# A change to a kernel

A Trainium2 kernel in Tile. Each change is traced through the code before it is run; then its result is given, and at the end why.

## The inputs

From the reference program:

~~~python
D_MODEL = 1024
BATCH = 1
SEQ = 256
DEPTH = 2
N_EVEN = (DEPTH + 1) // 2
N_ODD = DEPTH // 2
MLSTM_HEADS = 4
MLSTM_HEAD_DIM = 128
MLSTM_W = MLSTM_HEADS * MLSTM_HEAD_DIM
MLSTM_CHUNK = 128
CONV_K = 4
NSA_HEADS = 8
NSA_GROUPS = 2
NSA_HPG = NSA_HEADS // NSA_GROUPS
NSA_HEAD_DIM = 64
NSA_W = NSA_HEADS * NSA_HEAD_DIM
NSA_KV_W = NSA_GROUPS * NSA_HEAD_DIM
CMP_LEN = 32
CMP_STRIDE = 16
CMP_HIDDEN = 128
SEL_BLOCK = 64
SEL_TOPK = 16
WINDOW = 512
Q_BLOCK = 128
ROPE_THETA = 500000.0
ROPE_DIM = NSA_HEAD_DIM // 4
EVEN_MIX_W = MLSTM_W + NSA_W
MLSTM_SPLITS = (MLSTM_W,) * 5 + (MLSTM_HEADS, MLSTM_HEADS)
NSA_SPLITS = (NSA_W,) + (NSA_KV_W,) * 6 + (3 * NSA_HEADS, NSA_W)
MLSTM_COLS = sum(MLSTM_SPLITS)
NSA_COLS = sum(NSA_SPLITS)
EVEN_IN_COLS = MLSTM_COLS + NSA_COLS
HGRN_HEADS = 8
HGRN_HEAD_DIM = 128
HGRN_W = HGRN_HEADS * HGRN_HEAD_DIM
HGRN_CHUNK = 64
ODD_IN_COLS = 4 * HGRN_W
EPS = 1e-6
NEG = -1e30
N_MIXERS = 3
POOL_WINDOWS = (2, 4, 8, 16)
SGU_CHUNK = 128
def setup_inputs(seed=0):
    out = dict(first_inputs(seed))
    for name, value in second_inputs(seed + 1).items():
        if name != "x":
            out[name + "_2"] = value
    return out
def setup_inputs(seed=0):
    import zlib
    import numpy as np
    out = dict(_drawn_inputs(seed))
    spreads = {}
    factors = {'norm_w': 2.876,
     'mlstm_conv_b': 22.182,
     'mlstm_head_norm': 8.0,
     'nsa_q_norm': 8.0,
     'nsa_k_norm': 8.0,
     'cmp_k_pos': 8.0,
     'cmp_v_pos': 3.764,
     'hgrn_head_norm': 20.189,
     'sgu_ln_g_2': 38.056,
     'sgu_ln_b_2': 200.0,
     'sgu_b_s_2': 26.128,
     'od_b_in': 4.008,
     'ada_b_2': 8.0,
     'norm_mix_g_2': 5.767,
     'norm_mlp_g_2': 8.0,
     'pool_w_2': 2.799,
     'pool_scale_2': 8.0}
    for name, (base, spread) in spreads.items():
        noise = np.random.default_rng([zlib.crc32(name.encode()), seed]).standard_normal(out[name].shape)
        drawn = base * np.exp(spread * noise) if base else spread * noise
        out[name] = __import__('jax').numpy.asarray(drawn.astype(out[name].dtype))
    for name, factor in factors.items():
        out[name] = (out[name] * factor).astype(out[name].dtype)
    return out
~~~

## The kernel

This version passes the check below. Parts that the changes do not touch are left out, as marked.

~~~python
from contextlib import ExitStack
import concourse.bass as bass
import concourse.tile as tile
import numpy as np
from concourse import mybir
from concourse._compat import with_exitstack
F32 = mybir.dt.float32
F32R = mybir.dt.float32r
BF16 = mybir.dt.bfloat16
U32 = mybir.dt.uint32
AF = mybir.ActivationFunctionType
ALU = mybir.AluOpType
AX = mybir.AxisListType
PSUM = bass.MemoryType.PSUM
D = 1024
T = 256
KT = 8
DFF = 4096
EPS = 1e-6
NEG = -1e30
EV_TILES = [
    "kc", "vc", "ks", "kw", "nq0", "nq1", "nq2", "nq3", "G", "sv0", "sv1",
# ... lines 23 to 25 left out
LEVELS = (0, 1, 2, 4, 8, 16, 32, 64, 128)
class _Columns:
    def __init__(self, *parts):
        self.at, n = {}, 0
        for name, width in parts:
            self.at[name] = (n, width)
            n += width
        self.n = n
    def of(self, tile_, name):
        a, w = self.at[name]
        return tile_[:, a : a + w]
PRM = _Columns(
    ("ev_b", 35), ("f_bias", 1), ("conv_w", 32), ("conv_b", 8),
    ("m_norm", 4), ("q_norm", 1), ("k_norm", 3), ("ck_pos", 16), ("cv_pos", 16),
    ("od_b", 24), ("lb", 16), ("h_norm", 8), ("ada_b", 96), ("mix_g", 16),
    ("mlp_g", 16), ("pool_s", 8), ("final_g", 8),
    ("ln_g", 8), ("ln_b", 8),
)
CST = _Columns(
    ("ident", 128), ("blk", 128), ("perm", 128), ("cos", 256), ("sin", 256),
    ("mneg", 128), ("nneg", 128), ("cneg", 32), ("valid", 2),
)
CS2 = _Columns(("lvl", 192), ("band", 1536), ("triu", 128))
ROWS = {"v": (0, 512), "sv": (512, 256), "iv": (768, 1024), "b_s": (1792, 1024), "c": (2816, 1024)}
@with_exitstack
def tile_kernel(ctx: ExitStack, tc: tile.TileContext, io: dict, out: bass.AP):
    nc = tc.nc
    V, S, G, PE = nc.vector, nc.scalar, nc.gpsimd, nc.tensor
    count = [0]
    def mk(pool, shape, dtype=F32, tag=None, bufs=None):
        count[0] += 1
        kw = {} if bufs is None else {"bufs": bufs}
        return pool.tile(list(shape), dtype, tag=tag or f"t{count[0]}", name=f"{tag or 't'}_{count[0]}", **kw)
    base = ctx.enter_context(tc.tile_pool(name="base", bufs=1))
    wpool = ctx.enter_context(tc.tile_pool(name="wpool", bufs=1))
    psg = ctx.enter_context(tc.tile_pool(name="psg", bufs=3, space=PSUM))
    psm = ctx.enter_context(tc.tile_pool(name="psm", bufs=2, space=PSUM))
    psa = ctx.enter_context(tc.tile_pool(name="psa", bufs=1, space=PSUM))
    def gbank():
        return mk(psg, [128, 512], F32, "g")
    banks = [0]
    def mbank(i=None):
        if i is None:
            banks[0] ^= 1
            i = banks[0]
        return mk(psm, [128, 512], F32, f"m{i}")
    def after(ins, befores):
        dep = mybir.DependencyInfo(mybir.DependencyClass.NoSync, mybir.DependencyReason.DATA)
        for b in befores:
            tc.add_manual_dep(ins.ins, b.ins.name, dep, reason="order")
        return ins
    cst = mk(base, [128, CST.n], F32, "cst")
    prm = mk(base, [128, PRM.n], F32, "prm")
    norm_w = mk(base, [128, 16], F32, "norm_w")
    xT = mk(base, [128, KT, T], F32, "xT")
    nc.scalar.dma_start(norm_w, io["norm_w"])
    def load_x(k):
        nc.sync.dma_start(xT[:, k : k + 2, :], io["xT"][k // 2].rearrange("p (k t) -> p k t", k=2))
    def P(name, i=None, n=1):
        a, w = PRM.at[name]
        return prm[:, a : a + w] if i is None else prm[:, a + i : a + i + n]
    def C(name):
        return CST.of(cst, name)
    cs2 = mk(base, [128, 192], F32, "cs2")
    lvl = cs2[:, 0:192].rearrange("p (l j) -> p l j", l=6)
    ident = C("ident")
    eps = mk(base, [128, 1], F32, "eps")
    G.memset(eps, EPS)
    lneps = mk(base, [128, 1], F32, "lneps")
    G.memset(lneps, 1e-5)
    ones = mk(base, [128, 128], F32, "ones")
    G.memset(ones, 1.0)
    def warm(n):
        ps = mbank()
        for _ in range(n):
            PE.matmul(ps[:, 0:128], ones, ones, start=True, stop=True)
    ident_bf = mk(base, [128, 128], BF16, "identbf")
    def load_constants():
        nc.sync.dma_start(cst, io["cst"])
        nc.sync.dma_start(cs2, io["cs2"][:, 0:192])
        V.tensor_copy(ident_bf, ident)
    def bcast_rows(pool, name):
        a, n = ROWS[name]
        t = mk(pool, [128, n], F32, f"row_{name}")
        src = io["rows"]
        nc.sync.dma_start(t, bass.AP(tensor=src.tensor, offset=src.offset + a, ap=[[0, 128], [1, n]]))
        return t
    lead = [0]
    def load_raw(src, n=2048):
        raw = mk(wpool, [128, 2048], F32, "raw", bufs=3)
        nc.sync.dma_start(raw[:, :n], src)
        return raw
    def split_w(raw, piece, halves=False):
        hi = mk(wpool, [128, 1024], F32R, "whi", bufs=4)
        lo = mk(wpool, [128, 1024], F32R, "wlo", bufs=4)
        r = raw[:, piece * 1024 : (piece + 1) * 1024]
        with tc.high_priority(offset=lead[0]):
            for c in [slice(0, 1024)] if not halves else [slice(0, 512), slice(512, 1024)]:
                S.copy(hi[:, c], r[:, c])
                V.tensor_sub(lo[:, c], r[:, c], hi[:, c])
        return hi, lo
    class Weights:
        def __init__(self, src):
            self.src, self.raw, self.split = src, {}, {}
        def first(self, c0, c1, src):
            if not self.raw:
                self.raw[0] = mk(wpool, [128, 2048], F32, "raw", bufs=3)
            nc.scalar.dma_start(self.raw[0][:, c0:c1], src)
        def ahead(self, i, n):
            self.split = {i: self.piece(i, n, True)}
        def piece(self, i, n, halves=False):
            if i in self.split:
                return self.split.pop(i)
            c = i // 2
            if c not in self.raw:
                self.raw = {c: load_raw(self.src(c))}
            hi, lo = split_w(self.raw[c], i % 2, halves)
            return [w.rearrange("p (k n) -> p k n", n=n) for w in (hi, lo)]
    def tile_T(ps, w, i, pair):
        wh, wl = w.piece(i, 128)
        mm_T(ps, lambda k: wh[:, k, :], lambda k: wl[:, k, :], pair.hi, pair.lo, range(KT))
    def tiles_tok(w, i, pair, n, evict):
        ps = [gbank()[:, :n] for _ in range(2)]
        m = 1024 // n
        for part in range(KT // m):
            wh, wl = w.piece(i + part, n)
            for tb in range(2):
                ts_ = slice(tb * 128, tb * 128 + 128)
                for j in range(m):
                    k = part * m + j
# ... lines 156 to 161 left out
    def split(hi, lo, full):
        S.copy(hi, full)
        V.tensor_sub(lo, full, hi)
    def mm_T(ps, wh, wl, ah, al, ks, first=True, last=True):
        for i, k in enumerate(ks):
            st = first and i == 0
            sp = last and i == len(ks) - 1
            PE.matmul(ps, wh(k), ah(k), start=st, stop=False)
            PE.matmul(ps, wh(k), al(k), start=False, stop=False)
            PE.matmul(ps, wl(k), ah(k), start=False, stop=sp)
    act = ctx.enter_context(tc.tile_pool(name="act", bufs=4))
    tmp = ctx.enter_context(tc.tile_pool(name="tmp", bufs=2))
    class Pair:
        def __init__(self, extra=0, pool=act):
            self.w, self.parts, self.pool = T + extra, {}, pool
        def part(self, p):
            if p not in self.parts:
                self.parts[p] = [mk(self.pool, [128, 4, T + 2], F32R, t)[:, :, : self.w] for t in ("ahi", "alo")]
            return self.parts[p]
        def hi(self, k):
            return self.part(k // 4)[0][:, k % 4, :]
        def lo(self, k):
            return self.part(k // 4)[1][:, k % 4, :]
        def put(self, k, full):
            split(self.hi(k), self.lo(k), full)
    def rstd_from(ps, scale, r):
        tab[0].activation(r, ps, AF.Ln, bias=eps, scale=scale)
        tab[0].activation(r, r, AF.Exp, scale=-0.5)
    tab = [None]
    class Norm:
        def __init__(self, gain=None, shift=None, two=True):
            self.gain, self.acc, self.ps, self.pair = gain, None, None, None
            if gain is not None:
                self.pair = Pair(0 if shift is None else 2)
            self.shift, self.two = shift, two
        def feed(self, k, i=None):
            self.operand(k)
            self.square(k, i)
# ... lines 200 to 228 left out
        def column(self):
            pt = mbank()
            for tb in range(2):
                PE.transpose(pt[:, tb * 128 : tb * 128 + 128], self.r[:, tb * 128 : tb * 128 + 128], ident)
            c = mk(base, [128, 2], F32, "rcol", bufs=2)
            V.tensor_copy(c, pt[:, 0:256].rearrange("p (b n) -> p b n", b=2)[:, :, 0])
            return c
        def scaled(self, ps):
            t = mk(tmp, [128, T], F32, "nt", bufs=3)
            V.tensor_tensor(t, ps[:, :T], self.r, op=ALU.mult)
            return t
    def out_proj(src, pair, evict, side=0, every=1):
        w = Weights(lambda c: src[c])
        for n in range(8):
            if every and n % every == 0:
                step(side)
            ps = gbank()[:, :T]
            tile_T(ps, w, n, pair)
            evict(n, ps)
    def add_x(norm):
        def f(n, ps):
            V.tensor_tensor(xT[:, n, :], xT[:, n, :], ps, op=ALU.add)
            norm.feed(n)
        return f
    def scaled_add(gate, norm=None):
        def f(n, ps, i=None):
            V.scalar_tensor_tensor(xT[:, n, :], ps, gate[:, n : n + 1], xT[:, n, :], op0=ALU.mult, op1=ALU.add)
            if norm is not None:
                norm.feed(n, i)
        return f
# ... lines 259 to 274 left out
    PACE = ((0, 30), (256, 36), (512, 60), (640, 66), (704, 66), (960, 72))
    def pace(tiles):
        u = done[1]
        done[1] += tiles
        for (u0, s0), (u1, s1) in zip(PACE, PACE[1:]):
            if u0 <= u < u1:
                while done[0] * (u1 - u0) < s0 * (u1 - u0) + (s1 - s0) * (u - u0):
                    step(12)
    def step(upto):
        if done[0] < 6 * upto:
            done[0] += 1
            with tc.high_priority(offset=-50):
                next(side[0])
    def finish(upto):
        while done[0] < 6 * upto:
            step(upto)
    class Table:
        def __init__(self, name, last=None):
            load = tc.keep_in_program_order(S.preload_act_table_set(name))
            self.load = after(load, last.uses if last else [])
            self.uses = [self.load]
        def activation(self, *a, **kw):
            ins = after(S.activation(*a, **kw), [self.load])
            self.uses.append(ins)
            return ins
    GELU = "gelu_and_others"
    EXP_TANH = "exp_and_others"
    EXP_LN, SIG, SILU = "natural_log_exp_and_others", "sigmoid_and_others", "silu_and_others"
    def even_layer(norm, nxt, w):
        with ExitStack() as es:
            ev = es.enter_context(tc.tile_pool(name="ev", bufs=1))
            et = es.enter_context(tc.tile_pool(name="et", bufs=2))
# ... lines 307 to 318 left out
            def tanh(out_, in_, **kw):
                tab[0].activation(out_, in_, AF.Tanh, **kw)
# ... lines 321 to 377 left out
            def run(it, n=1):
                for _ in range(n):
                    next(it)
                    if early:
                        step(2)
            nout = mk(ev, [128, 4, T], F32, "nout")
            mout = mk(ev, [128, 4, T], F32, "num")
            early = []
            columns(EV_TILES[:6])
# ... lines 387 to 394 left out
            columns(EV_TILES[6:11])
            ns = nsa(ev, et, nqk, sv, gsb, cpair, nout)
            ml = mlstm(ev, et, qk, v, gsb, mout, tanh)
            run(ns)
            run(ml)
            tab[0] = Table(EXP_TANH, tab[0])
            th = mk(wpool, [128, 1024], F32, "araw", bufs=2)
            tanh(th, crow, scale=0.5)
            V.scalar_tensor_tensor(crow, th, 1.0, crow, op0=ALU.add, op1=ALU.mult)
            V.tensor_scalar(crow, crow, 0.5, None, op0=ALU.mult)
# ... lines 405 to 425 left out
    def mlstm(ev, et, qk, v, gsb, num, tanh):
        H = 4
        mneg_bf = mk(ev, [128, 128], BF16, "mnegbf")
        V.tensor_copy(mneg_bf, C("mneg"))
        u = mk(et, [4, T], F32, "w1", bufs=4)
        f = gsb[32:36, :]
        S.activation(u, f, AF.Abs)
        tab[0].activation(u, u, AF.Exp, scale=-1.0)
        tab[0].activation(u, u, AF.Ln, bias=1.0)
        V.scalar_tensor_tensor(u, f, 0.0, u, op0=ALU.min, op1=ALU.subtract)
        bc = mk(ev, [4, T], F32, "bcum")
        V.tensor_tensor_scan(bc, u, u, 0.0, ALU.add, ALU.bypass)
        a = gsb[0:4, :]
        V.tensor_tensor(a, a, bc, op=ALU.subtract)
        mr = mk(ev, [4, T], F32, "mrow")
        V.tensor_tensor_scan(mr, a, a, 0.0, ALU.max, ALU.bypass)
        V.scalar_tensor_tensor(bc, bc, -1.0, mr, op0=ALU.mult, op1=ALU.subtract)
        V.tensor_scalar(bc, bc, 41.0, None, op0=ALU.min)
        V.tensor_scalar(mr, mr, -1.0, None, op0=ALU.mult)
        rows = mk(ev, [128, 640], F32R, "rows")
        G.memset(rows.bitcast(U32), 0)
        for c, r in ((slice(0, 256), mr), (slice(256, 384), mr[:, 128:256]), (slice(384, 640), bc)):
            S.copy(rows[0:4, c], r)
            V.tensor_sub(rows[32:36, c], r, rows[0:4, c])
        two = mk(ev, [128, H], F32R, "two")
        V.tensor_tensor(two, ident[:, 0:4], ident[:, 32:36], op=ALU.add)
        acol = mk(ev, [128, 2, H], F32, "acol")
        pt = mbank(1)
        for sb in range(2):
            PE.transpose(pt[:, sb * H : sb * H + H], a[:, sb * 128 : sb * 128 + 128], ident[0:4, 0:4])
        V.tensor_copy(acol, pt[:, : 2 * H].rearrange("p (s h) -> p s h", s=2))
        yield
        t4 = mk(ev, [128, H, T], F32, "cpt4")
        for h in range(H):
            for x in (qk[:, h, :], qk[:, 4 + h, :]):
                th = mk(et, [128, T], F32, "w1", bufs=4)
                tanh(th, x, scale=0.5)
                V.scalar_tensor_tensor(x, th, 1.0, x, op0=ALU.add, op1=ALU.mult)
            sel = two[:, h : h + 1].to_broadcast([128, 128])
            pb = mbank(1)
            PE.matmul(pb[:, 0:384], sel, rows[:, 0:384], start=True, stop=False, skip_group_check=True)
            diag = pb.rearrange("p (s t) -> p s t", s=2)[:, :, 0:128]
            PE.matmul(diag, ident_bf, mneg_bf[:, None, :].to_broadcast([128, 2, 128]), start=False, stop=True, skip_group_check=True)
            e = mk(et, [128, 384], F32, "mE")
            S.activation(e[:, 0:256], pb[:, 0:256], AF.Exp, bias=acol[:, 0, h : h + 1])
            S.activation(e[:, 256:384], pb[:, 256:384], AF.Exp, bias=acol[:, 1, h : h + 1])
            ps = mbank(1)
            kT, qT = qk[:, 4 + h, :], qk[:, h, :]
            PE.matmul(ps[:, 0:256], kT[:, 0:128], qT, start=True, stop=True)
            PE.matmul(ps[:, 256:384], kT[:, 128:256], qT[:, 128:256], start=True, stop=True)
            p = e
            V.scalar_tensor_tensor(p, ps[:, 0:384], 0.25 * 128.0 ** -0.5, e, op0=ALU.mult, op1=ALU.mult)
            po = mbank(1)
            hs = slice(h * 128, h * 128 + 128)
            PE.matmul(po[:, 0:256], v[:, 0, hs], p[:, 0:256], start=True, stop=False)
            PE.matmul(po[:, 128:256], v[:, 1, hs], p[:, 256:384], start=False, stop=True)
            PE.matmul(po[:, 256:512], ones, p[:, 0:256], start=True, stop=False)
            PE.matmul(po[:, 384:512], ones, p[:, 256:384], start=False, stop=True)
            pm = mbank(1)
            PE.matmul(pm[:, 0:T], sel, rows[:, 384:640], start=True, stop=True)
            e2 = mk(et, [128, T], F32, "w1", bufs=4)
            S.activation(e2, pm[:, 0:T], AF.Exp, scale=2.0)
            d2 = mk(et, [128, T], F32, "w1", bufs=4)
            S.activation(d2, po[:, 256:512], AF.Square)
            V.tensor_tensor(d2, e2, d2, op=ALU.max)
            S.copy(num[:, h, :], po[:, 0:256])
            sq = mk(et, [128, T], F32, "w1", bufs=4)
            S.activation(sq, po[:, 0:256], AF.Square, scale=128.0 ** -0.5)
            pn = mbank(1)
            PE.matmul(pn[:, 0:T], ones, sq, start=True, stop=True)
            V.scalar_tensor_tensor(t4[:, h, :], d2, EPS, pn[:, 0:T], op0=ALU.mult, op1=ALU.add)
            yield
        tab[0].activation(t4, t4, AF.Ln)
        tab[0].activation(t4, t4, AF.Exp, scale=-0.5)
        for h in range(H):
            V.scalar_tensor_tensor(num[:, h, :], num[:, h, :], P("m_norm", h), t4[:, h, :], op0=ALU.mult, op1=ALU.mult)
        yield
    def nsa(ev, et, nqk, sv, gsb, cpair, nout):
        nneg_bf = mk(ev, [128, 128], BF16, "nnegbf")
        V.tensor_copy(nneg_bf, C("nneg"))
        cneg_bf = mk(ev, [128, 2, 16], BF16, "cnegbf")
        V.tensor_copy(cneg_bf, C("cneg").rearrange("p (b n) -> p b n", b=2))
        blk, perm = C("blk"), C("perm")
        def norm_rope(x, n, gains, cosv, sinv, w):
            sq = mk(ev, [128, n, w], F32, "A", bufs=2)
            S.activation(sq, x, AF.Square)
            r = mk(ev, [128, n, w], F32, "A", bufs=2)
            step = max(1, 512 // w)
            for i in range(0, n, step):
                m = min(step, n - i)
                ps = mbank(0)
                PE.matmul(ps[:, : m * w], blk, sq[:, i : i + m, :].rearrange("p a b -> p (a b)"), start=True, stop=True)
                tab[0].activation(r[:, i : i + m, :].rearrange("p a b -> p (a b)"), ps[:, : m * w], AF.Ln, bias=eps, scale=1.0 / 64)
            S.activation(r, r, AF.Exp, scale=-0.5)
            for i in range(n):
                V.scalar_tensor_tensor(x[:, i, :], x[:, i, :], gains(i), r[:, i, :], op0=ALU.mult, op1=ALU.mult)
            for i in range(0, n, step):
                m = min(step, n - i)
                ps = mbank(0)
                PE.matmul(ps[:, : m * w], perm, x[:, i : i + m, :].rearrange("p a b -> p (a b)"), start=True, stop=True)
                V.tensor_tensor(sq[:, i : i + m, :], ps[:, : m * w].rearrange("p (a b) -> p a b", b=w),
                                sinv[:, None, :].to_broadcast([128, m, w]), op=ALU.mult)
            V.tensor_tensor(x, x, cosv[:, None, :].to_broadcast([128, n, w]), op=ALU.mult)
            V.tensor_tensor(x, x, sq, op=ALU.add)
        hid = mk(ev, [128, 2, 2, 16], F32, "hid")
        psh = mbank()
        for c, nm in enumerate(("ck", "cv")):
            w1 = load_raw(io[nm + "_w1"])
            X = mk(et, [128, 16, 2, 16], F32, "cX", bufs=1)
            G.memset(X, 0.0)
            for g in range(2):
                pos = P(nm + "_pos")
                for hf in range(2):
                    p0 = 64 * hf
                    b1 = cpair[p0 : p0 + 64, c, g, 1:2]
                    vw = bass.AP(tensor=b1.tensor, offset=b1.offset, ap=[list(b1.ap[0]), [2, 16], [16, 15]])
                    V.tensor_tensor(X[p0 : p0 + 64, :, g, 0:15], vw, pos[p0 : p0 + 64, :, None].to_broadcast([64, 16, 15]), op=ALU.add)
            for i in range(16):
                p0 = 32 * (i % 4)
                PE.matmul(psh[p0 : p0 + 32, c * 128 : c * 128 + 128], X[:, i, :, :].rearrange("p g n -> p (g n)"), w1[:, i * 128 : (i + 1) * 128],
                          start=i < 4, stop=i > 11, tile_position=(0, p0))
        hp4 = mk(et, [128, 256], F32, "w1", bufs=4)
        S.copy(hp4, psh[:, 0:256])
        psh = mbank()
        for c in range(2):
            PE.matmul(psh[:, c * 32 : c * 32 + 32], hp4[:, c * 128 : c * 128 + 128], lvl[:, 0, :], start=True, stop=True)
# ... lines 552 to 554 left out
        V.tensor_tensor(u_, x_, x_, op=ALU.mult)
        V.tensor_scalar(u_, u_, 0.044715, 1.0, op0=ALU.mult, op1=ALU.add)
        V.tensor_tensor(u_, u_, x_, op=ALU.mult)
        V.tensor_scalar(u_, u_, -50.0, None, op0=ALU.max)
        S.activation(u_, u_, AF.Exp, scale=-2.0 * (2.0 / np.pi) ** 0.5)
        V.tensor_scalar(u_, u_, 1.0, None, op0=ALU.add)
        V.reciprocal(u_, u_)
        V.tensor_tensor(hid.rearrange("p c g n -> p (c g n)"), x_, u_, op=ALU.mult)
        qg = mk(ev, [128, 1], F32, "qgain")
        S.mul(qg, P("q_norm"), 0.125)
        gains = lambda i: qg if i < 4 else P("k_norm", i - 3)
        for i0, m in ((4, 2), (0, 4)):
            norm_rope(nqk[:, i0 : i0 + m, :], m, lambda i: gains(i0 + i), C("cos"), C("sin"), T)
        kblk = mk(ev, [128, 2, 2, T], F32, "kblk")
        G.memset(kblk, 0.0)
        for g in range(2):
            S.copy(kblk[64 * g : 64 * g + 64, g, :, :], nqk[64 * g : 64 * g + 64, 4:6, :])
        w2 = mk(ev, [128, 128], F32, "cw2")
        nc.sync.dma_start(w2, io["c_w2"])
        kcmp = mk(ev, [128, 1, 15], F32, "kcmp")
        ps = mbank(0)
        for g in range(2):
            PE.matmul(ps[64 * g : 64 * g + 64, 0:15], w2[:, 0:64], hid[:, 0, g, 0:15], start=True, stop=True)
        V.tensor_copy(kcmp[:, 0, :], ps[:, 0:15])
        norm_rope(kcmp, 1, lambda i: P("k_norm", 0), C("cos")[:, 31:256:16], C("sin")[:, 31:256:16], 15)
        kcb = mk(ev, [128, 2, 15], F32, "kcb")
        G.memset(kcb, 0.0)
        for g in range(2):
            S.copy(kcb[64 * g : 64 * g + 64, g, :], kcmp[64 * g : 64 * g + 64, 0, :])
        hid4 = mk(et, [128, 2, 4, 32], F32, "w1", bufs=4)
        G.memset(hid4, 0.0)
        V.tensor_copy(hid4[:, :, :, 0:16], hid[:, 1, :, None, :].to_broadcast([128, 2, 4, 16]))
        vcp = mk(ev, [128, 2, 4, 64], F32, "vcp")
        G.memset(vcp, 0.0)
        ps = mbank(0)
        for g in range(2):
            PE.matmul(ps[:, g * 64 : g * 64 + 64], hid4[:, g, :, :].rearrange("p r n -> p (r n)"), w2[:, 64:128], start=True, stop=True)
        for r in range(4):
            S.copy(vcp[32 * r : 32 * r + 32, :, r, :], ps[32 * r : 32 * r + 32, 0:128].rearrange("p (g e) -> p g e", g=2))
        gtok = mk(ev, [128, 2, 24], F32, "gtok")
        pt = mbank(0)
        for tb in range(2):
            PE.transpose(pt[:, tb * 128 : tb * 128 + 128], gsb[:, tb * 128 : tb * 128 + 128], ident)
        V.tensor_scalar(gtok, pt[:, 0:256].rearrange("p (b n) -> p b n", b=2)[:, :, 64:88], -80.0, None, op0=ALU.max)
        S.activation(gtok, gtok, AF.Exp, scale=-1.0)
        V.tensor_scalar(gtok, gtok, 1.0, None, op0=ALU.add)
        V.reciprocal(gtok, gtok)
        valid = C("valid")
        for tb in range(2):
            gc = gtok[:, tb, :].rearrange("p (h b) -> p h b", b=3)[:, :, 0]
            V.tensor_scalar(gc, gc, valid[:, tb : tb + 1], None, op0=ALU.mult)
        yield
        for qb in range(2):
            n = 128 * (qb + 1)
            qs = slice(qb * 128, qb * 128 + 128)
            nmx = mk(et, [128, 4, 2, 2], F32, "nnmx")
            sm = mk(et, [128, 4, 2, 2], F32, "nsm")
            mxc = mk(et, [128, 8], F32, "nmxc")
            smc = mk(et, [128, 8], F32, "nsmc")
            gate = gtok[:, qb, :].rearrange("p (g j b) -> p j g b", g=2, b=3)
            pc = mbank(0)
            pcv = pc[:, 0:128].rearrange("p (h n) -> p h n", h=8)[:, :, 0:15]
            PE.matmul(pcv, ident_bf, cneg_bf[:, qb, None, 0:15].to_broadcast([128, 8, 15]), start=True, stop=False, skip_group_check=True)
            for j in range(4):
                PE.matmul(pcv[:, j::4, :], nqk[:, j, qs], kcb, start=False, stop=True, skip_group_check=True)
            V.tensor_reduce(mxc, pcv, axis=AX.X, op=ALU.max)
            ec = mk(et, [128, 2, 4, 32], F32, "nEc")
            G.memset(ec, 0.0)
            ecv = ec.rearrange("p g r n -> p (g r) n")[:, :, 0:15]
            V.tensor_tensor(ecv, pcv, mxc[:, :, None].to_broadcast([128, 8, 15]), op=ALU.subtract)
            S.activation(ecv, ecv, AF.Exp)
            V.tensor_reduce(smc, ecv, axis=AX.X, op=ALU.add)
            V.reciprocal(smc, smc)
            V.tensor_tensor(smc.rearrange("p (g j) -> p j g", g=2), smc.rearrange("p (g j) -> p j g", g=2), gate[:, :, :, 0], op=ALU.mult)
            V.tensor_tensor(ecv, ecv, smc[:, :, None].to_broadcast([128, 8, 15]), op=ALU.mult)
            pt = mbank(0)
            for g in range(2):
                PE.transpose(pt[:, g * 128 : g * 128 + 128], ec[:, g, :, :].rearrange("p r n -> p (r n)"), ident)
            ptc = mk(et, [128, 2, 128], F32, "nPtc")
            S.copy(ptc, pt[:, 0:256].rearrange("p (g q) -> p g q", g=2))
            po = mk(psa, [128, 512], F32, "long")
            pov = po.rearrange("p (j q) -> p j q", j=4)
            for j in range(4):
                E = mk(ev, [128, 2, 2, n], F32, "A", bufs=2)
                for g in range(2):
                    ps = mbank(0)
                    pv = ps[:, 0 : 2 * n].rearrange("p (b n) -> p b n", b=2)
                    PE.matmul(pv, nqk[:, j, qs], kblk[:, g, :, 0:n], start=True, stop=False)
                    PE.matmul(pv[:, :, n - 128 : n], ident_bf, nneg_bf[:, None, :].to_broadcast([128, 2, 128]), start=False, stop=True)
                    V.tensor_reduce(nmx[:, j, g, :], pv, axis=AX.X, op=ALU.max, negate=True)
                    for b in range(2):
                        S.activation(E[:, g, b, :], pv[:, b, :], AF.Exp, bias=nmx[:, j, g, b : b + 1],
                                     accum_out=sm[:, j, g, b : b + 1])
                V.reciprocal(sm[:, j], sm[:, j])
                V.tensor_tensor(sm[:, j], sm[:, j], gate[:, j, :, 1:3], op=ALU.mult)
                for g in range(2):
                    for b in range(2):
                        x, r = E[:, g, b, :], sm[:, j, g, b : b + 1]
                        if g:
                            V.tensor_scalar(x, x, r, None, op0=ALU.mult)
                        else:
                            S.mul(x, x, r)
                    pt = mbank(0)
                    nb = qb + 1
                    for b in range(2):
                        for i in range(nb):
                            o = (b * nb + i) * 128
                            PE.transpose(pt[:, o : o + 128], E[:, g, b, i * 128 : i * 128 + 128], ident)
                    pT = mk(et, [128, 2, nb, 128], F32, "nPT")
                    S.copy(pT.rearrange("p b i q -> p (b i q)"), pt[:, 0 : 2 * n])
                    dst = pov[64 * g : 64 * g + 64, j, :]
                    for b in range(2):
                        for i in range(nb):
                            vv = sv[:, i, b * 128 + 64 * g : b * 128 + 64 * g + 64]
                            PE.matmul(dst, vv, pT[:, b, i, :], start=b == 0 and i == 0, stop=False, skip_group_check=True)
                    PE.matmul(dst, vcp[:, g, j, :], ptc[:, g, :], start=False, stop=True, skip_group_check=True)
                if j < 3:
                    yield
            S.copy(nout[:, :, qs], pov)
            yield
    def hgrn_layer(norm, nxt):
        with ExitStack() as es:
            hp = es.enter_context(tc.tile_pool(name="hp", bufs=1))
            ht = es.enter_context(tc.tile_pool(name="ht", bufs=2))
            lg = P("lb").rearrange("p (r k) -> p r k", r=2)
            lb = mk(hp, [128, 8], F32, "lb")
            omlb = mk(hp, [128, 8], F32, "omlb")
            e = mk(hp, [128, 2, 8], F32, "lbe")
            V.tensor_tensor(lb, lg[:, 0, :], lg[:, 1, :], op=ALU.max)
            V.tensor_tensor(e, lg, lb[:, None, :].to_broadcast([128, 2, 8]), op=ALU.subtract)
            S.activation(e, e, AF.Exp)
            V.tensor_tensor(omlb, e[:, 0, :], e[:, 1, :], op=ALU.add)
            V.reciprocal(omlb, omlb)
            V.tensor_tensor(lb, e[:, 0, :], omlb, op=ALU.mult)
            V.tensor_tensor(omlb, e[:, 1, :], omlb, op=ALU.mult)
            V.tensor_scalar(omlb, lb, -1.0, 1.0, op0=ALU.mult, op1=ALU.add)
            nb = mk(hp, [128, 8], F32, "nfb")
            V.tensor_scalar(nb, P("od_b", 0, 8), -1.0, None, op0=ALU.mult)
            row_iv = bcast_rows(hp, "iv")
            pair = norm.pair
            y = Pair()
            rcol = norm.column()
            tot = mk(hp, [128, 8, T], F32, "hf")
# ... lines 698 to 702 left out
            def col(part, h, fn):
                ps = gbank()[:, :T]
                if part == 3 or h < 4:
                    step(5)
                tile_T(ps, w, part * 8 + h, pair)
                fn(h, ps)
            def ev_f(h, ps):
                t = norm.scaled(ps)
                tab[0].activation(tot[:, h, :], t, AF.Sigmoid, bias=P("od_b", h))
                tab[0].activation(kk[:, h, :], t, AF.Sigmoid, bias=nb[:, h : h + 1], scale=-1.0)
                S.activation(tot[:, h, :], tot[:, h, :], AF.Identity, scale=omlb[:, h : h + 1], bias=lb[:, h : h + 1])
                S.mul(kk[:, h, :], kk[:, h, :], omlb[:, h : h + 1])
            def silu(out, t, b):
                tab[0].activation(out, t, AF.Silu, bias=b)
            def ev_q(h, ps):
                silu(qq[:, h, :], norm.scaled(ps), P("od_b", 8 + h))
            def ev_z(h, ps):
                silu(z[:, h, :], norm.scaled(ps), P("od_b", 16 + h))
                S.mul(z[:, h, :], z[:, h, :], P("h_norm", h))
            def iv_cols(h0):
                step(5)
                step(5)
                c0 = h0 * 128
                tiles_tok(w, 8 + h0, pair, 512, lambda tb, ps: V.scalar_tensor_tensor(
                    iv[:, tb, c0 : c0 + 512], ps, rcol[:, tb : tb + 1], row_iv[:, c0 : c0 + 512], op0=ALU.mult, op1=ALU.add))
            def levels(h0, AT):
                hs = slice(h0, h0 + 4)
                G.memset(AT, 0.0)
                diag = AT.rearrange("p h (x j) -> p h x j", j=128)[:, :, 0::2, :]
                AC = mk(ht, [128, 8, 32], F32, "hAC")
                q4, k4, f4 = [a[:, hs, :].rearrange("p h t -> p (h t)") for a in (qq, kk, tot)]
                def pair_mm(out, p0, s0, j0, n):
                    PE.matmul(out, k4[:, s0 : s0 + n], q4[:, j0 : j0 + n], start=True, stop=True, tile_position=(0, p0))
                tt = f4
                for li, L in enumerate(LEVELS):
                    yield
                    ps = mbank()
                    if L <= 16:
                        pv = ps[:, 0:256].rearrange("p (a j) -> p a j", a=8)
                        for a in range(8):
                            for b in range(4):
                                p0 = 32 * b
                                pair_mm(pv[p0 : p0 + 32, a, :], p0, a * 128 + p0, a * 128 + p0, 32)
                        mask = lvl[:, li, None, :].to_broadcast([128, 8, 32])
                        if L == 0:
                            V.tensor_tensor(AC, pv, mask, op=ALU.mult)
                        else:
                            V.copy_predicated(AC, mask.bitcast(U32), pv)
                        if L == 16:
                            for b in range(4):
                                p = slice(32 * b, 32 * b + 32)
                                (S.copy if b % 2 else V.tensor_copy)(diag[p, :, :, p], AC[p].rearrange("p (h c) j -> p h c j", c=2))
                    elif L == 32:
                        pv = ps[:, 0:256].rearrange("p (a j) -> p a j", a=8)
                        for a in range(8):
                            for p0 in (0, 64):
                                pair_mm(pv[p0 : p0 + 32, a, :], p0, a * 128 + p0, a * 128 + p0 + 32, 32)
                        for p0 in (0, 64):
                            p = slice(p0, p0 + 32)
                            S.copy(diag[p, :, :, p0 + 32 : p0 + 64], pv[p].rearrange("p (h c) j -> p h c j", c=2))
                    elif L == 64:
                        pv = ps[0:64].rearrange("p (a j) -> p a j", a=8)
                        for a in range(8):
                            pair_mm(pv[:, a, :], 0, a * 128, a * 128 + 64, 64)
                        S.copy(diag[0:64, :, :, 64:128], pv.rearrange("p (h c) j -> p h c j", c=2))
                    else:
                        pv = ps.rearrange("p (h j) -> p h j", h=4)
                        for i in range(4):
                            pair_mm(pv[:, i, :], 0, i * 256, i * 256 + 128, 128)
                        S.copy(AT[:, :, 128:256], pv)
                        break
                    if L == 0:
# ... lines 775 to 782 left out
                    if L < 64:
                        tt = mk(ht, [128, 512], F32, "htot")[:, 0:nb]
                        V.tensor_tensor(tt, tv[:, :, 0], tv[:, :, 1], op=ALU.mult)
            def values(h0, AT):
                for i0 in (0, 2):
                    sq = mk(ht, [128, 512], F32, "hsq")
                    for i in (i0, i0 + 1):
                        h = h0 + i
                        po = mbank()[:, :T]
                        PE.matmul(po, iv[:, 0, h * 128 : h * 128 + 128], AT[:, i, 0:256], start=True, stop=False)
                        PE.matmul(po[:, 128:256], iv[:, 1, h * 128 : h * 128 + 128], AT[:, i, 256:384], start=False, stop=True)
                        c = (i - i0) * T
                        S.activation(sq[:, c : c + T], po, AF.Square)
                        V.tensor_tensor(z[:, h, :], z[:, h, :], po, op=ALU.mult)
                    ps = mbank()
                    PE.matmul(ps, ones, sq, start=True, stop=True)
                    tab[0].activation(sq, ps, AF.Ln, bias=eps, scale=1.0 / 128)
                    tab[0].activation(sq, sq, AF.Exp, scale=-0.5)
                    for i in (i0, i0 + 1):
                        c, zh = (i - i0) * T, z[:, h0 + i, :]
                        V.tensor_tensor(zh, zh, sq[:, c : c + T], op=ALU.mult)
                        y.put(h0 + i, zh)
            def f_q(h0):
                tab[0] = Table(SIG, tab[0])
                for h in range(h0, h0 + 4):
                    yield col(0, h, ev_f)
                tab[0] = Table(SILU, tab[0])
                for h in range(h0, h0 + 4):
                    yield col(2, h, ev_q)
# ... lines 812 to 826 left out
    def pool_layer(band, mod, norm, nxt):
        with ExitStack() as es:
            pp = es.enter_context(tc.tile_pool(name="pp", bufs=1))
# ... lines 830 to 870 left out
    def mlp(layer, mod, norm, nxt):
        with ExitStack() as es:
            mp = es.enter_context(tc.tile_pool(name="mp", bufs=1))
# ... lines 874 to 920 left out
    def sgu_consts(sp):
        triu = mk(sp, [128, 128], F32, "triu")
        nc.scalar.dma_start(triu, CS2.of(io["cs2"], "triu"))
        ws = mk(sp, [128, 8, 128], F32, "ws")
        nc.scalar.dma_start(ws, io["sgu_w_s"])
        row_s = bcast_rows(sp, "b_s").rearrange("p (h t) -> p h t", h=8)
        return triu, ws, row_s
    def sgu_prepare(triu, ws, row_s):
        V.tensor_tensor(ws, ws, triu[:, None, :].to_broadcast([128, 8, 128]), op=ALU.mult)
        for h in range(0, 8, 4):
            ps = mbank()
            PE.matmul(ps, ones, ws[:, h : h + 4, :].rearrange("p h t -> p (h t)"), start=True, stop=True)
            for i in range(h, h + 4):
                V.scalar_tensor_tensor(row_s[:, i, :], ps[:, (i - h) * 128 : (i - h + 1) * 128], P("ln_b", i), row_s[:, i, :], op0=ALU.mult, op1=ALU.add)
    def sgu_layer(consts, mod, gains, norm, nxt):
        with ExitStack() as es:
            sp = es.enter_context(tc.tile_pool(name="sp", bufs=1))
            st_ = es.enter_context(tc.tile_pool(name="st", bufs=2))
# ... lines 939 to 941 left out
            w = Weights(lambda c: io["sgu_w_in"][c])
            def gelu_tile(dst, n):
                pace(8)
                ps = gbank()[:, : norm.pair.w]
                tile_T(ps, w, n, norm.pair)
                t = norm.scaled(ps)
                b = mk(tmp, [128, 1], F32, "nb", bufs=3)
                V.tensor_copy(b, ps[:, T : T + 1])
                tab[0].activation(dst, t, AF.Gelu, bias=b)
# ... lines 951 to 1009 left out
    with ExitStack() as es:
        bp = es.enter_context(tc.tile_pool(name="bp", bufs=1))
# ... lines 1012 to 1018 left out
    consts = sgu_consts(ctx.enter_context(tc.tile_pool(name="sc", bufs=1)))
# ... lines 1020 to 1087 left out
def _take(a, cols):
    cols = np.asarray(cols)
    got = np.take(a, np.maximum(cols, 0), axis=-1)
    got[..., cols < 0] = 0
    return got
def _pieces(w, k, n):
    K, N = w.shape
    a = w.reshape(K // (128 * k), k, 128, N // n, n).transpose(3, 0, 2, 1, 4)
    return a.reshape(-1, 128, k * n)
def _paired(*pieces):
    p = np.concatenate(pieces)
    return np.ascontiguousarray(p.reshape(-1, 2, 128, 1024).transpose(0, 2, 1, 3)).reshape(-1, 128, 2048)
# ... lines 1100 to 1104 left out
    tiles = _ev_columns()
    tok = ("v0", "v1", "v2", "v3", "sv0", "sv1")
    w, ps = g["ev_w_in"][0], []
# ... lines 1108 to 1129 left out
    for nm, src in (("ck", "cmp_k"), ("cv", "cmp_v")):
        a[nm + "_w1"] = np.ascontiguousarray(g[src + "_w1"][0].reshape(16, 128, 128).transpose(1, 0, 2)).reshape(128, 2048)
    a["c_w2"] = np.concatenate([g["cmp_k_w2"][0], g["cmp_v_w2"][0]], 1)
    def per_part(v):
        v = np.asarray(v).reshape(-1, 128)
        return v.T
# ... lines 1136 to 1171 left out
def kernel(**inputs):
# ... lines 1173 to 1177 left out
    for name, a in packed.items():
        arrays[f"in_{name}_dram"] = a
        io[name] = nc.dram_tensor(f"in_{name}_dram", a.shape, mybir.dt.from_np(a.dtype), kind="ExternalInput").ap()
    out = nc.dram_tensor("out_0_dram", (128, KT, T), F32, kind="ExternalOutput").ap()
# ... lines 1182 to 1187 left out
~~~

## The check

Each version is built for the chip and then run in the instruction-level simulator with its race detector on. The run must end, and the outputs must be finite and agree with the reference within bounds. A version can fail by a data race, a semaphore race, a deadlock, NaN or inf, wrong values, a read of memory that it has not written, or a refusal by the build. The simulator fills memory that was never written with NaN and refuses most reads of bytes that still belong to an earlier tile. Tile gives a tile its slot at its first write; tiles of one tag take their slots in the order in which the code first writes them, while other ready work may be reordered; a deadlock over slots is found when the kernel is built. The race detector takes semaphore waits and drains, with what follows from them, as order. Queue order serves between TensorE's matmuls and transposes, except in the row-tile case below; on another engine it does not order a compute instruction's write after an earlier compute instruction's read, whatever the distance. It also counts as data races, when nothing orders them, two engines on one PSUM bank and 32-partition quadrant, reads included; two matmuls from different row tiles of one tiling mode into one bank and quadrant; and two Pool instructions in which different Q7 cores both read or both write the same 16 partitions, the cores being counted from each operand's start partition. A wait on an engine's compute instruction covers its earlier compute instructions. Most reads of SBUF or PSUM bytes last written under another tensor's name are refused, padding included.

## Change 1, to the kernel above

~~~diff
--- before.py
+++ after.py
@@ -59,16 +59,16 @@
     base = ctx.enter_context(tc.tile_pool(name="base", bufs=1))
     wpool = ctx.enter_context(tc.tile_pool(name="wpool", bufs=1))
     psg = ctx.enter_context(tc.tile_pool(name="psg", bufs=3, space=PSUM))
-    psm = ctx.enter_context(tc.tile_pool(name="psm", bufs=2, space=PSUM))
+    psm = ctx.enter_context(tc.tile_pool(name="psm", bufs=3, space=PSUM))
     psa = ctx.enter_context(tc.tile_pool(name="psa", bufs=1, space=PSUM))
     def gbank():
         return mk(psg, [128, 512], F32, "g")
     banks = [0]
     def mbank(i=None):
         if i is None:
-            banks[0] ^= 1
-            i = banks[0]
-        return mk(psm, [128, 512], F32, f"m{i}")
+            banks[0] = (banks[0] + 1) % 4
+            i = int(banks[0] == 3)
+        return mk(psm, [128, 512], F32, f"m{i}", bufs=1 if i else 3)
     def after(ins, befores):
         dep = mybir.DependencyInfo(mybir.DependencyClass.NoSync, mybir.DependencyReason.DATA)
         for b in befores:
@@ -481,16 +481,16 @@
             PE.matmul(po[:, 128:256], v[:, 1, hs], p[:, 256:384], start=False, stop=True)
             PE.matmul(po[:, 256:512], ones, p[:, 0:256], start=True, stop=False)
             PE.matmul(po[:, 384:512], ones, p[:, 256:384], start=False, stop=True)
+            d2 = mk(et, [128, T], F32, "w1", bufs=4)
+            S.activation(d2, po[:, 256:512], AF.Square)
+            S.copy(num[:, h, :], po[:, 0:256])
+            sq = mk(et, [128, T], F32, "w1", bufs=4)
+            S.activation(sq, po[:, 0:256], AF.Square, scale=128.0 ** -0.5)
             pm = mbank(1)
             PE.matmul(pm[:, 0:T], sel, rows[:, 384:640], start=True, stop=True)
             e2 = mk(et, [128, T], F32, "w1", bufs=4)
             S.activation(e2, pm[:, 0:T], AF.Exp, scale=2.0)
-            d2 = mk(et, [128, T], F32, "w1", bufs=4)
-            S.activation(d2, po[:, 256:512], AF.Square)
             V.tensor_tensor(d2, e2, d2, op=ALU.max)
-            S.copy(num[:, h, :], po[:, 0:256])
-            sq = mk(et, [128, T], F32, "w1", bufs=4)
-            S.activation(sq, po[:, 0:256], AF.Square, scale=128.0 ** -0.5)
             pn = mbank(1)
             PE.matmul(pn[:, 0:T], ones, sq, start=True, stop=True)
             V.scalar_tensor_tensor(t4[:, h, :], d2, EPS, pn[:, 0:T], op0=ALU.mult, op1=ALU.add)
@@ -604,49 +604,61 @@
             gc = gtok[:, tb, :].rearrange("p (h b) -> p h b", b=3)[:, :, 0]
             V.tensor_scalar(gc, gc, valid[:, tb : tb + 1], None, op0=ALU.mult)
         yield
-        for qb in range(2):
-            n = 128 * (qb + 1)
-            qs = slice(qb * 128, qb * 128 + 128)
-            nmx = mk(et, [128, 4, 2, 2], F32, "nnmx")
-            sm = mk(et, [128, 4, 2, 2], F32, "nsm")
-            mxc = mk(et, [128, 8], F32, "nmxc")
-            smc = mk(et, [128, 8], F32, "nsmc")
-            gate = gtok[:, qb, :].rearrange("p (g j b) -> p j g b", g=2, b=3)
-            pc = mbank(0)
-            pcv = pc[:, 0:128].rearrange("p (h n) -> p h n", h=8)[:, :, 0:15]
-            PE.matmul(pcv, ident_bf, cneg_bf[:, qb, None, 0:15].to_broadcast([128, 8, 15]), start=True, stop=False, skip_group_check=True)
-            for j in range(4):
-                PE.matmul(pcv[:, j::4, :], nqk[:, j, qs], kcb, start=False, stop=True, skip_group_check=True)
-            V.tensor_reduce(mxc, pcv, axis=AX.X, op=ALU.max)
-            ec = mk(et, [128, 2, 4, 32], F32, "nEc")
-            G.memset(ec, 0.0)
-            ecv = ec.rearrange("p g r n -> p (g r) n")[:, :, 0:15]
-            V.tensor_tensor(ecv, pcv, mxc[:, :, None].to_broadcast([128, 8, 15]), op=ALU.subtract)
-            S.activation(ecv, ecv, AF.Exp)
-            V.tensor_reduce(smc, ecv, axis=AX.X, op=ALU.add)
-            V.reciprocal(smc, smc)
-            V.tensor_tensor(smc.rearrange("p (g j) -> p j g", g=2), smc.rearrange("p (g j) -> p j g", g=2), gate[:, :, :, 0], op=ALU.mult)
-            V.tensor_tensor(ecv, ecv, smc[:, :, None].to_broadcast([128, 8, 15]), op=ALU.mult)
-            pt = mbank(0)
-            for g in range(2):
-                PE.transpose(pt[:, g * 128 : g * 128 + 128], ec[:, g, :, :].rearrange("p r n -> p (r n)"), ident)
-            ptc = mk(et, [128, 2, 128], F32, "nPtc")
-            S.copy(ptc, pt[:, 0:256].rearrange("p (g q) -> p g q", g=2))
-            po = mk(psa, [128, 512], F32, "long")
-            pov = po.rearrange("p (j q) -> p j q", j=4)
-            for j in range(4):
-                E = mk(ev, [128, 2, 2, n], F32, "A", bufs=2)
-                for g in range(2):
+        class Half:
+            def __init__(self, qb):
+                self.qb, self.n, self.qs = qb, 128 * (qb + 1), slice(qb * 128, qb * 128 + 128)
+                self.nmx = mk(et, [128, 4, 2, 2], F32, "nnmx")
+                self.sm = mk(et, [128, 4, 2, 2], F32, "nsm")
+                self.gate = gtok[:, qb, :].rearrange("p (g j b) -> p j g b", g=2, b=3)
+                self.E = {}
+            def compressed(self):
+                qb, qs, gate = self.qb, self.qs, self.gate
+                mxc = mk(et, [128, 8], F32, "nmxc")
+                smc = mk(et, [128, 8], F32, "nsmc")
+                pc = mbank(0)
+                pcv = pc[:, 0:128].rearrange("p (h n) -> p h n", h=8)[:, :, 0:15]
+                PE.matmul(pcv, ident_bf, cneg_bf[:, qb, None, 0:15].to_broadcast([128, 8, 15]), start=True, stop=False, skip_group_check=True)
+                for j in range(4):
+                    PE.matmul(pcv[:, j::4, :], nqk[:, j, qs], kcb, start=False, stop=True, skip_group_check=True)
+                V.tensor_reduce(mxc, pcv, axis=AX.X, op=ALU.max)
+                ec = mk(et, [128, 2, 4, 32], F32, "nEc")
+                G.memset(ec, 0.0)
+                ecv = ec.rearrange("p g r n -> p (g r) n")[:, :, 0:15]
+                V.tensor_tensor(ecv, pcv, mxc[:, :, None].to_broadcast([128, 8, 15]), op=ALU.subtract)
+                S.activation(ecv, ecv, AF.Exp)
+                V.tensor_reduce(smc, ecv, axis=AX.X, op=ALU.add)
+                V.reciprocal(smc, smc)
+                V.tensor_tensor(smc.rearrange("p (g j) -> p j g", g=2), smc.rearrange("p (g j) -> p j g", g=2), gate[:, :, :, 0], op=ALU.mult)
+                V.tensor_tensor(ecv, ecv, smc[:, :, None].to_broadcast([128, 8, 15]), op=ALU.mult)
+                self.ec = ec
+            def scores(self, j):
+                n, qs = self.n, self.qs
+                E = self.E[j] = mk(ev, [128, 2, 2, n], F32, "A", bufs=2)
+                m = 2 if n == 128 else 1
+                for g in range(0, 2, m):
                     ps = mbank(0)
-                    pv = ps[:, 0 : 2 * n].rearrange("p (b n) -> p b n", b=2)
-                    PE.matmul(pv, nqk[:, j, qs], kblk[:, g, :, 0:n], start=True, stop=False)
-                    PE.matmul(pv[:, :, n - 128 : n], ident_bf, nneg_bf[:, None, :].to_broadcast([128, 2, 128]), start=False, stop=True)
-                    V.tensor_reduce(nmx[:, j, g, :], pv, axis=AX.X, op=ALU.max, negate=True)
-                    for b in range(2):
-                        S.activation(E[:, g, b, :], pv[:, b, :], AF.Exp, bias=nmx[:, j, g, b : b + 1],
-                                     accum_out=sm[:, j, g, b : b + 1])
+                    pv = ps.rearrange("p (b n) -> p b n", n=n)
+                    PE.matmul(pv, nqk[:, j, qs], kblk[:, g : g + m, :, 0:n].rearrange("p g b n -> p (g b) n"), start=True, stop=False)
+                    PE.matmul(pv[:, :, n - 128 : n], ident_bf, nneg_bf[:, None, :].to_broadcast([128, 2 * m, 128]), start=False, stop=True)
+                    gb = slice(2 * g, 2 * g + 2 * m)
+                    nm, sm = [a[:, j].rearrange("p g b -> p (g b)") for a in (self.nmx, self.sm)]
+                    V.tensor_reduce(nm[:, gb], pv, axis=AX.X, op=ALU.max, negate=True)
+                    e = E.rearrange("p g b n -> p (g b) n")
+                    for i in range(2 * m):
+                        c = 2 * g + i
+                        S.activation(e[:, c, :], pv[:, i, :], AF.Exp, bias=nm[:, c : c + 1], accum_out=sm[:, c : c + 1])
+            def values(self, j):
+                n, sm, nb, E = self.n, self.sm, self.qb + 1, self.E.pop(j)
+                if j == 0:
+                    pt = mbank(0)
+                    for g in range(2):
+                        PE.transpose(pt[:, g * 128 : g * 128 + 128], self.ec[:, g, :, :].rearrange("p r n -> p (r n)"), ident)
+                    self.ptc = mk(et, [128, 2, 128], F32, "nPtc")
+                    S.copy(self.ptc, pt[:, 0:256].rearrange("p (g q) -> p g q", g=2))
+                    self.po = mk(psa, [128, 512], F32, "long")
+                pov = self.po.rearrange("p (j q) -> p j q", j=4)
                 V.reciprocal(sm[:, j], sm[:, j])
-                V.tensor_tensor(sm[:, j], sm[:, j], gate[:, j, :, 1:3], op=ALU.mult)
+                V.tensor_tensor(sm[:, j], sm[:, j], self.gate[:, j, :, 1:3], op=ALU.mult)
                 for g in range(2):
                     for b in range(2):
                         x, r = E[:, g, b, :], sm[:, j, g, b : b + 1]
@@ -654,23 +666,32 @@
                             V.tensor_scalar(x, x, r, None, op0=ALU.mult)
                         else:
                             S.mul(x, x, r)
+                pTs, m = [], 2 if n == 128 else 1
+                for g in range(0, 2, m):
                     pt = mbank(0)
-                    nb = qb + 1
-                    for b in range(2):
-                        for i in range(nb):
-                            o = (b * nb + i) * 128
-                            PE.transpose(pt[:, o : o + 128], E[:, g, b, i * 128 : i * 128 + 128], ident)
-                    pT = mk(et, [128, 2, nb, 128], F32, "nPT")
-                    S.copy(pT.rearrange("p b i q -> p (b i q)"), pt[:, 0 : 2 * n])
+                    x = E[:, g : g + m].rearrange("p g b (i s) -> p (g b i) s", s=128)
+                    for i in range(4):
+                        PE.transpose(pt[:, i * 128 : i * 128 + 128], x[:, i, :], ident)
+                    pT = mk(et, [128, m, 2, nb, 128], F32, "nPT")
+                    S.copy(pT.rearrange("p g b i q -> p (g b i q)"), pt)
+                    pTs += [pT[:, i] for i in range(m)]
+                for g in range(2):
                     dst = pov[64 * g : 64 * g + 64, j, :]
                     for b in range(2):
                         for i in range(nb):
                             vv = sv[:, i, b * 128 + 64 * g : b * 128 + 64 * g + 64]
-                            PE.matmul(dst, vv, pT[:, b, i, :], start=b == 0 and i == 0, stop=False, skip_group_check=True)
-                    PE.matmul(dst, vcp[:, g, j, :], ptc[:, g, :], start=False, stop=True, skip_group_check=True)
-                if j < 3:
-                    yield
-            S.copy(nout[:, :, qs], pov)
+                            PE.matmul(dst, vv, pTs[g][:, b, i, :], start=b == 0 and i == 0, stop=False, skip_group_check=True)
+                    PE.matmul(dst, vcp[:, g, j, :], self.ptc[:, g, :], start=False, stop=True, skip_group_check=True)
+                if j == 3:
+                    S.copy(nout[:, :, self.qs], pov)
+        halves = [Half(0), Half(1)]
+        todo = [(h, j) for h in halves for j in range(4)]
+        for i, (h, j) in enumerate(todo):
+            for h2, j2 in todo[: 2] if i == 0 else todo[i + 1 : i + 2]:
+                if j2 == 0:
+                    h2.compressed()
+                h2.scores(j2)
+            h.values(j)
             yield
     def hgrn_layer(norm, nxt):
         with ExitStack() as es:
~~~

### Trace

**1. The diff, hunk by hunk.**
- Pool line: the default `bufs` of `psm` goes from 2 to 3.
- `mbank`: the counter now runs mod 4. Tag `m0` gets 3 buffers and tag `m1` gets 1.
- `mlstm`: the three readers of `po` move ahead of `pm`. The order of the `w1` tiles becomes `d2`, `sq`, `e2`.
- `nsa`, second part: a class `Half` with `compressed`, `scores` and `values`. It touches tags `nnmx`, `nsm`, `nmxc`, `nsmc`, `nEc`, `A`, `nPtc`, `nPT`, `m0` and `long`.
- `nsa` end: a software-pipelined loop over 8 (half, j) pairs, with one yield each.

**2. PSUM space.** Before: `g` 3 + `m0` 2 + `m1` 2 + `long` 1 = 8 banks. After: 3 + 3 + 1 + 1 = 8. Both tags are always made through `bufs=1 if i else 3`, so the new default of 3 applies to neither. The Trainium skill gives 8 banks of 2 KiB per partition, so this fits exactly.

**3. The anonymous `mbank()` sequence.** The counter goes 1, 2, 3, 0, which gives `m0, m0, m1, m0`. Any four consecutive anonymous calls ask for three `m0` and one `m1`, and that is what exists. `int(banks[0] == 3)` is a plain 0 or 1.

**4. Can `m1` with one buffer deadlock in `mlstm`?** The check here is that each `m1` tile has all its accessors in the code before the next `m1` tile's first write.
- Setup `pt`: two transposes, then `V.tensor_copy(acol, ...)`, then the yield. Closed.
- Head 0: `pb` is read by the two `S.activation(e[...])`, and only then is `ps` written. `ps` is read by `V.scalar_tensor_tensor(p, ps...)`, and only then is `po` written.
- `po` is read by `d2`, by `S.copy(num...)` and by `sq`, all now before `PE.matmul(pm...)`. In the old order `d2` came after `pm`, so one buffer would have hung there; the move removes that.
- `pm` is read by `e2` before `pn`. `pn` is read by the `t4` line before the yield.
- Heads 1 to 3 repeat this, and no `m1` tile crosses a yield.

**5. The `w1` rotation, 4 buffers.** A head writes `th`, `th`, `d2`, `sq`, `e2`. `e2` needs the first `th` released; its reader is the `V.scalar_tensor_tensor(x, th...)` at the head's start. The next head's first `th` can take the slot of the second `th`, and its second that of `e2` or `sq`; `d2`'s last reader is the `t4` line, also before the yield. `V.tensor_tensor(d2, e2, d2, op=ALU.max)` comes after both writers. No cycle.

**6. Anonymous users with one `m1`.** `column`, `levels`, `values` (hgrn) and `sgu_prepare` each consume a bank before they take another. In hgrn `values`, `po` is read by Square and by the `z` multiply before the next `mbank()`; `levels` yields before it takes `ps`, not while it holds it in the printed lines. The two `psh` tiles in `nsa` are consecutive; the first is emptied by `S.copy(hp4, ...)` before the second is written. `Norm`'s bodies, `ada`, `mlp`, `pool_layer` and `sgu_layer` are left out; whether one of them holds an `m1` bank across a yield cannot be read here.

**7. The pipelined loop by hand.** `todo` is (0,0)…(0,3),(1,0)…(1,3).
- i=0: `todo[:2]` gives compressed(0), scores(0,0), scores(0,1), then values(0,0).
- i=1: scores(0,2), values(0,1).
- i=3: compressed(1), scores(1,0), values(0,3).
- i=7: the slice is empty, then values(1,3).

Each pair is scored once, before its values. There are eight yields; the old code had 3 + 1 per half, also eight, so the caller's `next` count still matches.

**8. Tag `A`, two buffers.** E(0,0) and E(0,1) fill it. E(0,2) needs E(0,0) released, whose last readers are the transposes of values(0,0), emitted earlier. In the middle, E(1,0) at i=3 needs E(0,2), finished at i=2. At the end, E(1,3) at i=6 needs E(1,1), finished at i=5. The `m0` banks of values(0,0) also precede those of scores(0,2) in tag order, so a score bank waiting for E cannot starve the transposes that release it.

**9. The other tags.** `nnmx` and `nsm` have two tiles in two buffers. `nEc` has one per half. `long`: the second `po` is first written in values(1,0) at i=4, after `S.copy(nout[:, :, self.qs], pov)` at i=3. `nPT`: for n=256 both pT tiles are live before the value matmuls, which takes exactly two buffers. The next j's pT waits only for matmuls already emitted. Its size is 512 fp32 in both halves, the old maximum, so SBUF does not grow.

**10. Do the merged views in `scores` hold?** n=128: m=2, and `kblk[:, 0:2, :, 0:128]` has strides 512 and 256 for g and b, which merge to four steps of 256. The output is 4·128 = 512 columns, one bank. n=256: m=1, two runs of 256, also 512. The mask matmul adds on columns n−128 to n of every run with `[128, 2 * m, 128]`. The Trainium skill says that a matmul without `first_mm` adds where the bit is set, and the first matmul has just set all 512 columns. Only one accumulation group uses that bank.

**11. Max and sum columns.** `gb` is 0:4 for m=2, and 0:2 then 2:4 for m=1. `c = 2 * g + i` gives the same (g, b) column for bias, E and `accum_out`. All four columns of row j are written before `V.reciprocal(sm[:, j], ...)`.

**12. Views in `values`.** n=128: x is (g b i) with i of size 1, strides 256 and 128. n=256: g of size 1, b 256, i 128. Four transposes fill all 512 columns, and `S.copy(..., pt)` reads only written bytes. `pTs` holds two entries either way: two slices of one tile, or one slice of each of two. `pTs[g][:, b, i, :]` then matches `vv`.

**13. Accumulation in `po`.** For each g the chain starts at b=0, i=0 and ends with the `vcp` matmul. The start for j clears bits of the whole bank on quadrants 2g and 2g+1, but the groups of earlier j there are complete. g=0 and g=1 use different quadrants, and the contraction spans all 128 rows, so no row-tile pairs arise.

**14. Names and reads.** `self.ec`, `self.ptc` and `self.po` are set when j is 0, before later use, each on its own Half. `ec` is zeroed by `G.memset` before its 15-column write, so its transpose reads no unwritten bytes. No DMA, GpSimd operand or semaphore is added; waits come from Tile.

**15. Weighing.** No printed line yields a fault. The riskiest new access is the single `m1` bank in `mlstm`, closed by the readers of `po` standing before `PE.matmul(pm[:, 0:T], sel, ...)`. What remains is a left-out user holding `m1` long, which would be a build deadlock. The forecast is a pass.

Verdict before the run: it passes the check (chance of passing: 82 in 100).

### Result

The version passed the check.

## Why change 1 passed

A near version deadlocked:

~~~text
DeadlockException: Deadlock detected!
Tile m1_229_1294 (needed by I-1295, InstMatmult from kernel.py::485) is waiting for a slot of tag 'm1' of pool 'psm' (bufs=1); all of that tag's slots are held by m1_228_1289.
Tile nt_342_1850 (needed by I-1851, InstTensorTensor from kernel.py::238) is waiting for a slot of tag 'nt' of pool 'tmp' (bufs=3); all of that tag's slots are held by nt_325_1738, nt_331_1776, nt_336_1812.
Tile g_366_2007 (needed by I-2012, InstMatmult from kernel.py::169) is waiting for a slot of tag 'g' of pool 'psg' (bufs=3); all of that tag's slots are held by g_338_1819, g_353_1921, g_360_1964.
[cut]
~~~

From that version to this one:

~~~diff
--- before.py
+++ after.py
@@ -482,14 +482,14 @@
             PE.matmul(po[:, 256:512], ones, p[:, 0:256], start=True, stop=False)
             PE.matmul(po[:, 384:512], ones, p[:, 256:384], start=False, stop=True)
+            d2 = mk(et, [128, T], F32, "w1", bufs=4)
+            S.activation(d2, po[:, 256:512], AF.Square)
+            S.copy(num[:, h, :], po[:, 0:256])
+            sq = mk(et, [128, T], F32, "w1", bufs=4)
+            S.activation(sq, po[:, 0:256], AF.Square, scale=128.0 ** -0.5)
             pm = mbank(1)
             PE.matmul(pm[:, 0:T], sel, rows[:, 384:640], start=True, stop=True)
             e2 = mk(et, [128, T], F32, "w1", bufs=4)
             S.activation(e2, pm[:, 0:T], AF.Exp, scale=2.0)
-            d2 = mk(et, [128, T], F32, "w1", bufs=4)
-            S.activation(d2, po[:, 256:512], AF.Square)
             V.tensor_tensor(d2, e2, d2, op=ALU.max)
-            S.copy(num[:, h, :], po[:, 0:256])
-            sq = mk(et, [128, T], F32, "w1", bufs=4)
-            S.activation(sq, po[:, 0:256], AF.Square, scale=128.0 ** -0.5)
             pn = mbank(1)
             PE.matmul(pn[:, 0:T], ones, sq, start=True, stop=True)
@@ -685,5 +685,4 @@
                 if j == 3:
                     S.copy(nout[:, :, self.qs], pov)
-        yield
         halves = [Half(0), Half(1)]
         todo = [(h, j) for h in halves for j in range(4)]
~~~

The tightest place is tag `m1`, cut from two buffers to one by `bufs=1 if i else 3`. In `mlstm` each `mbank(1)` tile must lose its last reader before the next is first written.

The near version placed `pm = mbank(1)` and `PE.matmul(pm[:, 0:T], sel, ...)` before the three readers of `po`. Its message says m1_229_1294, needed by I-1295, a matmul at kernel.py::485, waits for the one slot held by m1_228_1289. Counted from the printed hunk, 485 is the `pm` matmul, so 228 is `po`; the four `po` matmuls fit between 1289 and 1294.

The cycle likely closes through `w1`: tiles of one tag are first written in code order, and there `e2` preceded `d2` and `sq`. `e2` reads `pm`, `pm` waits for `po`, and `po` waits for `d2` and `sq`, which stand behind `e2`. That order is Tile's stated rule; the held slot is in the message. The waits on `nt` and `g` are likely knock-on.

This version puts `S.activation(d2, po[:, 256:512], AF.Square)`, the `num` copy and `sq` before `pm`, with `e2` last of the three `w1` tiles. The diff also drops a `yield` before `halves` in `nsa`, which changes no access to an `m1` tile in `mlstm`. The earlier passing kernel had the late readers too; its second `m1` buffer gave `pm` a bank. No program came from the near build, so nothing of it reached a chip.

The trace in hindsight. The forecast was right. Step 4 decided it: it ran the `m1` tiles of a head one by one and said of the old order "one buffer would have hung there", which the near version's message bears out. It did not give the `w1` link, that `d2` and `sq` were queued behind `e2`, though step 5 lists the new order.

Step 6 left open whether an unprinted user holds `m1` across a yield, and step 7's yield count rests on a caller partly left out; the pass settles the yield count, and of the first only that no slot deadlock comes of it in this build. Recounted: eight PSUM banks, eight pairs with eight yields, five `w1` tiles per head in four buffers.

To carry over. When a tag is cut to one buffer, check that every reader of each tile precedes the next tile's first write, and that no reader's own output tile is queued in another tag behind one that needs that next tile.
